# A change to a kernel

A Trainium2 kernel in Tile. Each change is traced through the code before it is run; then its result is given, and at the end why.

## The inputs

From the reference program:

~~~python
D_MODEL = 1024
BATCH = 1
SEQ = 256
DEPTH = 2
N_META = 16
N_MIXERS = 2
POOL_WINDOWS = (2, 4, 8, 16)
N_POOL_GROUPS = len(POOL_WINDOWS)
POOL_GROUP = D_MODEL // N_POOL_GROUPS
DIFF_HEAD_DIM = 64
DIFF_HEADS = D_MODEL // (2 * DIFF_HEAD_DIM)
D_FF = 256 * ((8 * D_MODEL // 3 + 255) // 256)
Q_BLOCK = 128
EPS = 1e-6
N_POOL_LAYERS = (DEPTH + 1) // 2
N_ATTN_LAYERS = DEPTH // 2
kernel_name = 'hybrid_pool_diffattn_macaron'
_drawn_inputs = setup_inputs
def setup_inputs(seed: int = 0) -> dict:
    key = jax.random.key(seed)
    ks = jax.random.split(key, 20)
    f32 = jnp.float32
    nrm = lambda k, s, sc: jax.random.normal(k, s, f32) * sc
    gain = lambda k, s: 1.0 + 0.02 * jax.random.normal(k, s, f32)
    NP, NA = N_POOL_LAYERS, N_ATTN_LAYERS
    return {
        'x': jax.random.normal(ks[0], (BATCH, SEQ, D_MODEL), f32),
        'meta_tokens': nrm(ks[1], (N_META, D_MODEL), 1.0),
        'ffn_norm_pre': gain(ks[2], (DEPTH, 2, D_MODEL)),
        'ffn_norm_post': gain(ks[3], (DEPTH, 2, D_MODEL)),
        'ffn_w1': nrm(ks[4], (DEPTH, 2, D_MODEL, D_FF), D_MODEL ** -0.5),
        'ffn_w3': nrm(ks[5], (DEPTH, 2, D_MODEL, D_FF), D_MODEL ** -0.5),
        'ffn_w2': nrm(ks[6], (DEPTH, 2, D_FF, D_MODEL), D_FF ** -0.5),
        'mix_norm_pre': gain(ks[7], (DEPTH, D_MODEL)),
        'mix_norm_post': gain(ks[8], (DEPTH, D_MODEL)),
        'pool_w': nrm(ks[9], (NP, N_POOL_GROUPS, POOL_GROUP, POOL_GROUP), POOL_GROUP ** -0.5),
        'pool_b': nrm(ks[10], (NP, N_POOL_GROUPS, POOL_GROUP), 0.01),
        'pool_scale': 1.0 + 0.1 * jax.random.normal(ks[11], (NP, D_MODEL), f32),
        'attn_w_qkv': nrm(ks[12], (NA, D_MODEL, 3 * D_MODEL), D_MODEL ** -0.5),
        'attn_w_o': nrm(ks[13], (NA, D_MODEL, D_MODEL), D_MODEL ** -0.5),
        'attn_lambda_q1': nrm(ks[14], (NA, DIFF_HEAD_DIM), 0.1),
        'attn_lambda_k1': nrm(ks[15], (NA, DIFF_HEAD_DIM), 0.1),
        'attn_lambda_q2': nrm(ks[16], (NA, DIFF_HEAD_DIM), 0.1),
        'attn_lambda_k2': nrm(ks[17], (NA, DIFF_HEAD_DIM), 0.1),
        'attn_subln': gain(ks[18], (NA, 2 * DIFF_HEAD_DIM)),
    }
def setup_inputs(seed=0):
    import zlib
    import numpy as np
    out = dict(_drawn_inputs(seed))
    spreads = {}
    factors = {'ffn_norm_post': 3.119,
     'attn_lambda_q1': 200.0,
     'attn_subln': 200.0,
     'mix_norm_pre': 3.01,
     'mix_norm_post': 3.499}
    for name, (base, spread) in spreads.items():
        noise = np.random.default_rng([zlib.crc32(name.encode()), seed]).standard_normal(out[name].shape)
        drawn = base * np.exp(spread * noise) if base else spread * noise
        out[name] = __import__('jax').numpy.asarray(drawn.astype(out[name].dtype))
    for name, factor in factors.items():
        out[name] = (out[name] * factor).astype(out[name].dtype)
    return out
~~~

## The kernel

This version passes the check below. Parts that the changes do not touch are left out, as marked.

~~~python
import math
from contextlib import ExitStack
import concourse.bass as bass
import concourse.tile as tile
from concourse import mybir
from concourse._compat import with_exitstack
from concourse.masks import make_identity
F32 = mybir.dt.float32
F32R = mybir.dt.float32r
AF = mybir.ActivationFunctionType
ALU = mybir.AluOpType
ENG = mybir.EngineType
PSUM = bass.MemoryType.PSUM
P = 128
D = 1024
NK = D // P
NMETA = 16
SEQ = 256
L = NMETA + SEQ
FF = 2816
NB = FF // P
H = 8
HD = 64
EPS = 1e-6
WINDOWS = (2, 4, 8, 16)
NEG = -3.0e38
LAMBDA_INIT = 0.8 - 0.6 * math.exp(-0.3)
UNIT = 1024
W2_CUT = (8, 7, 7)
# ... lines 30 to 39 stand in the diff
C_ALL = 113
# ... lines 41 to 47 stand in the diff
        src, n = self.units[u][:2]
        self.raws[u] = self.raw_pool.tile([P, UNIT], F32, tag="raw", name="raw")
# ... lines 50 to 56 stand in the diff
        if u == len(self.units):
            return
# ... lines 59 to 64 stand in the diff
        hi = self.pool.tile([P, UNIT], F32R, tag="whi", name="whi", bufs=WT_BUFS + 1)
        self.nc.scalar.copy(out=hi[:, :n], in_=self.raws[u][:, :n])
        self.parts[u] = [hi, None]
    def split(self, count=1):
        for _ in range(count):
            u = self.done
            if u == len(self.units):
                return
            while self.highs <= min(u + 1, len(self.units) - 1):
# ... lines 74 to 79 stand in the diff
            hi = self.parts[u][0]
            self.nc.vector.tensor_tensor(lo[:, :n], raw[:, :n], hi[:, :n].bitcast(F32), ALU.subtract)
# ... lines 82 to 94 stand in the diff
def trunk(ctx, tc, ht, w13a, w13b, w2t, w2n, wqkva, wqkv, wo, wp, vec, lamv, mask, band, fix, gpost, out):
    nc = tc.nc
    ctx.enter_context(tc.manual_schedule(engines={ENG.PE, ENG.Activation, ENG.DVE, ENG.SP}))
    const = ctx.enter_context(tc.tile_pool(name="const", bufs=1))
    act = ctx.enter_context(tc.tile_pool(name="act", bufs=1))
    raw_pool = ctx.enter_context(tc.tile_pool(name="raw", bufs=RAW_BUFS))
    wt = ctx.enter_context(tc.tile_pool(name="wt", bufs=WT_BUFS))
    tmp = ctx.enter_context(tc.tile_pool(name="tmp", bufs=2))
    units = []
    early = ExitStack()
    bands = early.enter_context(tc.tile_pool(name="bands", bufs=1, side="right")).tile([P, 4, 672], F32R, name="bands")
    def up_units(i, b):
        return [(w13b[i, b - 3, c], 1024) for c in range(2)]
    def ffn_units(i):
        units.extend((w13a[i, k], 768) for k in range(NK))
        for b in range(3, NB):
            units.extend(up_units(i, b))
            if i == 0 and b % 4 == 0 and b < 20:
                units.append((band[:, b // 4 - 1], 672, bands[:, b // 4 - 1]))
        for j in range(NK):
            at = 0
            for m in W2_CUT:
# ... lines 117 to 123 stand in the diff
    units.extend((wqkv[hh, c], 1024) for hh in range(H - 2) for c in range(3))
    units.extend((wo[j], 1024) for j in range(NK))
    units.extend((w13a[3, k], 768) for k in range(NK))
    for b in range(3, NB):
        units.extend(up_units(3, b))
        units.append((w2n[b - 3], 1024))
    units.extend((w2n[b], 1024) for b in range(NB - 3, NB))
    w = Weights(nc, raw_pool, wt, units)
    h = [act.tile([P, L], F32, name=f"h{j}", tag=f"h{j}") for j in range(NK)]
    vt = const.tile([P, C_ALL], F32, name="vt")
    nc.scalar.dma_start(out=vt, in_=vec)
    for j in range(NK):
        nc.sync.dma_start(out=h[j], in_=ht[:, j, :])
        w.load_ahead(j + 1)
    ones = const.tile([P, P], F32, name="ones")
    nc.gpsimd.memset(ones, -0.5 / D)
    ones_e = const.tile([P, P], F32, name="ones_e")
    nc.gpsimd.memset(ones_e, -0.5 / P)
    eps_c = const.tile([P, 1], F32, name="eps_c")
    nc.gpsimd.memset(eps_c, EPS)
    zero_c = const.tile([P, 1], F32, name="zero_c")
    nc.gpsimd.memset(zero_c, 0.0)
    ident = const.tile([P, P], F32, name="ident")
    make_identity(nc, ident)
    dummy = const.tile([P, 1], F32, name="dummy")
    nc.scalar.activation(out=dummy, in_=eps_c, func=AF.Abs_reciprocal_sqrt)
    half = const.tile([P, 32], F32, name="half")
# ... lines 151 to 156 stand in the diff
    def mm3(out_ap, a, b, start, stop):
        nc.tensor.matmul(out_ap, lhsT=a[0], rhs=b[0], start=start, stop=False)
        nc.tensor.matmul(out_ap, lhsT=a[1], rhs=b[0], start=False, stop=False)
        nc.tensor.matmul(out_ap, lhsT=a[0], rhs=b[1], start=False, stop=stop)
    def wcol(parts, c, n=P):
        return parts[0][:, c:c + n], parts[1][:, c:c + n]
    def xcol(x, lo, hi):
        return x[0][:, lo:hi], x[1][:, lo:hi]
    def warm(bank, operand, count, n=256):
        idle = bank()
        for _ in range(count):
            nc.tensor.matmul(idle[:, :n], lhsT=operand[:, 0:P], rhs=operand[:, 0:n], start=True, stop=True)
    def newton(out, y, s, n, off):
        t = tmp.tile([P, L], F32, tag="nt", name="nt", bufs=1)[:, :n]
        nc.vector.tensor_tensor(t, y, y, ALU.mult)
        nc.vector.scalar_tensor_tensor(t, s, off, t, ALU.add, ALU.mult)
        nc.vector.scalar_tensor_tensor(out, t, 1.5, y, ALU.add, ALU.mult)
    def rsqrt_table(s, n, eps, tag, width=L):
        y = tmp.tile([P, width], F32, tag=f"ny{tag}", name="ny", bufs=1)[:, :n]
        nc.scalar.activation(out=y, in_=s, func=AF.Abs_reciprocal_sqrt, scale=-2.0, bias=eps_c if eps else zero_c)
        return y
    def rsqrt(s, n, eps, tag, width=L, ahead=None):
        y = rsqrt_table(s, n, eps, tag, width)
        if ahead is not None:
            table(ahead, y[:, 0:1])
        newton(y, y, s, n, -0.5 * EPS if eps else 0.0)
        return y
# ... lines 184 to 193 stand in the diff
            n = self.n
            for j, (a, b) in enumerate(self.post.ab):
                t = tmp.tile([P, L], F32, tag="rt", name="rt")
                nc.vector.tensor_tensor(t[:, :n], b[:, :n], self.post.y, ALU.mult)
# ... lines 198 to 241 stand in the diff
            nc.scalar.mul(out=hi, in_=h[j], mul=g)
# ... lines 243 to 253 stand in the diff
            self.sq = [None] * NK
# ... lines 255 to 266 stand in the diff
            if bias is None:
                nc.scalar.mul(out=o, in_=y, mul=g)
            else:
                nc.scalar.activation(out=o, in_=y, func=AF.Identity, scale=g, bias=bias)
        def squared(self, j, y, scale=1.0, bias=0.0, add=True):
            n = self.n
            sq = tmp.tile([P, L], F32, tag="sq", name="sq", bufs=3)
            nc.scalar.activation(out=sq[:, :n], in_=y, func=AF.Square, scale=scale, bias=bias)
            self.sq[j] = sq
            if add and j < NK - 1:
                self.add(j)
        def add(self, j):
            n, sq = self.n, self.sq[j]
            if self.acc is None:
                self.acc = sq
            else:
                acc = tmp.tile([P, L], F32, tag="pacc", name="pacc")
                nc.vector.tensor_tensor(acc[:, :n], self.acc[:, :n], sq[:, :n], ALU.add)
                self.acc = acc
        def rms(self, bank, eps):
            n = self.n
            s = bank()
            nc.tensor.matmul(s[:, :n], lhsT=ones, rhs=self.acc[:, :n], start=True, stop=False)
            nc.tensor.matmul(s[:, :n], lhsT=ones, rhs=self.sq[NK - 1][:, :n], start=False, stop=True)
            self.s, self.off = s[:, :n], -0.5 * EPS if eps else 0.0
            self.y = rsqrt_table(self.s, n, eps, "r1")
# ... lines 293 to 299 stand in the diff
                for q, n in enumerate(spans):
                    nc.tensor.matmul(us[q][:, :n], lhsT=parts[k][a][:, q * P:(q + 1) * P], rhs=x[:, :n],
                                     start=start, stop=stop)
                start = False
        res.begin()
        ahead = sum(x is not None for x in res.hi)
# ... lines 306 to 322 stand in the diff
            self.parts = {}
        def scale(self, u1):
            a = tmp.tile([P, L], F32, tag="ua", name="ua", bufs=3)
            nc.vector.tensor_tensor(a[:, :self.n], u1[:, :self.n], self.r2[:, :self.n], ALU.mult)
            return a
        def silu(self, a):
            self.s = a
            nc.scalar.activation(out=a[:, :self.n], in_=a[:, :self.n], func=AF.Silu)
            return a
        def product(self, b, s, u3):
            n, name = self.n, f"{b}" if self.per_block else ""
            bufs = 1 if self.per_block else 5
            nc.vector.tensor_tensor(s[:, :n], u3[:, :n], s[:, :n], ALU.mult)
            hi = self.pool.tile([P, n], F32R, tag="ghi" + name, name="ghi", bufs=bufs)
            lo = self.pool.tile([P, n], F32R, tag="glo" + name, name="glo", bufs=bufs)
            nc.scalar.copy(out=hi, in_=s[:, :n])
            self.parts[b] = (hi, lo)
            self.left = (lo, s, hi)
        def low(self):
            lo, s, hi = self.left
            nc.vector.tensor_tensor(lo, s[:, :self.n], hi.bitcast(F32), ALU.subtract)
        def group(self, us):
            ss = [self.silu(self.scale(us[2 * b])) for b in range(3)]
            left = []
            for b in range(3):
                self.product(b, ss[b], us[2 * b + 1])
                left.append(self.left)
            w.refill(1)
            for self.left in left:
                self.low()
            w.refill(1)
    def ffn(i, res, ps, post):
        n = L
        def bank():
            return ps.tile([P, 512], F32, tag="bank", name="bank")
        with tc.tile_pool(name=f"ffn{i}", bufs=1, reuse_waits="tile") as gp:
# ... lines 359 to 365 stand in the diff
            gate = Gate(n, r2, gp, True)
            gate.group(us)
            for b in range(3, NB):
                u1, u3 = bank(), bank()
                for c, u in enumerate((u1, u3)):
                    parts = w.take()
                    for k in range(NK):
                        mm3(u[:, :n], wcol(parts, k * P), res.x[k], k == 0, k == NK - 1)
                    if c == 0:
                        s = gate.silu(gate.scale(u1))
                        w.refill(2)
                    else:
                        gate.product(b, s, u3)
                        w.refill(1)
                        gate.low()
            table(AF.Abs_reciprocal_sqrt, gate.s[:, 0:1])
            for j in range(NK):
                y = bank()
                b = 0
                for q, m in enumerate(W2_CUT):
                    parts = w.take()
                    for o in range(m):
                        mm3(y[:, :n], wcol(parts, o * P), gate.parts[b], b == 0, b == NB - 1)
                        b += 1
                    if j < NK - 1 or q == 0:
                        w.refill(2)
                post.squared(j, y[:, :n])
                if j < NK - 1:
                    post.scaled(j, y[:, :n])
                    post.first(j)
            post.rms(bank, False)
            post.scaled(NK - 1, y[:, :n])
    def pool_mix(res, ps, post):
        def bank():
            return ps.tile([P, 512], F32, tag="bank", name="bank")
        tok = ((0, P), (P, 2 * P), (2 * P, L))
        rows = (P, P, NMETA)
        z = [[bank() for _ in rows] for _ in range(2)]
# ... lines 404 to 465 stand in the diff
        def bank():
            return bank_of[0]()
        o_parts = [None] * H
        st = {}
        def evac_q(hh, q):
            qf = ap.tile([P, SEQ], F32, tag="qf", name="qf", bufs=3)
            nc.vector.tensor_tensor(qf, q[:, :SEQ], st["r2"][:, :SEQ], ALU.mult)
            st[hh] = {"q": qf}
        def evac_k(hh, k):
            kf = ap.tile([P, L], F32, tag="kf", name="kf", bufs=3)
            nc.vector.tensor_tensor(kf[:, NMETA:], k[:, :SEQ], st["r2"][:, :SEQ], ALU.mult)
            nc.vector.tensor_tensor(kf[:, :NMETA], k[:, SEQ:L], st["r2"][:, SEQ:L], ALU.mult)
# ... lines 478 to 482 left out
        def scores(hh):
            qf, kf = st[hh]["q"], st[hh]["k"]
            out_s = []
            for c in range(2):
                rows = slice(c * HD, (c + 1) * HD)
                b = bank()
                nc.tensor.matmul(b[:, 0:144], lhsT=qf[rows, :P], rhs=kf[rows, :144], start=True, stop=True)
                nc.tensor.matmul(b[:, 144:144 + L], lhsT=qf[rows, P:], rhs=kf[rows, :], start=True, stop=True)
                out_s.append(b)
            return out_s
        def vtrans(hh):
            vf = st[hh]["v"]
            b = bank()
# ... lines 496 to 500 left out
            for c, m in ((0, P), (1, P), (2, 16)):
                nc.scalar.mul(out=vh[:m, c * P:(c + 1) * P], in_=b[:m, c * P:(c + 1) * P], mul=rc[:m, c:c + 1])
            st[hh]["vh"] = vh
        def softmax_max(hh, sb):
            mx = ap.tile([P, 4], F32, tag="mx", name="mx")
            es = []
            for c in range(2):
                for i, (s, m, n) in enumerate(((sb[c][:, 0:144], mask_t[:, 128:L], 144), (sb[c][:, 144:144 + L], mask_t, L))):
                    t = ap.tile([P, n], F32, tag=f"sc{c}{i}", name="sc")
                    nc.vector.tensor_tensor_reduce(out=t, in0=s, in1=m, scale=1.0, scalar=NEG, op0=ALU.add, op1=ALU.max,
                                                   accum_out=mx[:, 2 * c + i:2 * c + i + 1])
                    es.append(t)
            nc.vector.tensor_scalar(mx, mx, -(HD ** -0.5), None, ALU.mult)
# ... lines 514 to 521 left out
        def softmax_mix(hh):
            es, sm = st[hh]["es"][0], st[hh]["sm"]
            nc.vector.reciprocal(sm, sm)
            at = []
            for i in range(2):
                nc.vector.tensor_scalar(es[2 + i], es[2 + i], sm[:, 2 + i:3 + i], nlam, ALU.mult, ALU.mult)
            for i, n in ((0, 144), (1, L)):
                a = ap.tile([P, n], F32, tag=f"a{i}", name="a", bufs=3)
                nc.vector.scalar_tensor_tensor(a, es[i], sm[:, i:i + 1], es[2 + i], ALU.mult, ALU.add)
                at.append(a)
            st[hh]["a"] = at
        def atrans(hh):
            a0, a1 = st[hh]["a"]
            b1, b2 = bank(), bank()
# ... lines 536 to 540 left out
            at = ap.tile([P, 3 * P], F32, tag="at", name="at")
            am = ap.tile([16, 2 * P], F32, tag="am", name="am")
            nc.scalar.copy(out=at, in_=b1[:, 0:3 * P])
            nc.scalar.copy(out=am, in_=b2[:16, 0:2 * P])
            st[hh]["at"] = (at, am)
        def mix(hh):
            vh = st[hh]["vh"]
            at, am = st[hh]["at"]
            o = bank()
            nc.tensor.matmul(o[:, 0:256], lhsT=vh[:, 0:P], rhs=at[:, 0:256], start=True, stop=False)
            nc.tensor.matmul(o[:, P:256], lhsT=vh[:, P:2 * P], rhs=at[:, 256:384], start=False, stop=False)
            nc.tensor.matmul(o[:, 0:256], lhsT=vh[:16, 2 * P:3 * P], rhs=am, start=False, stop=True)
            sq = ap.tile([P, SEQ], F32, tag="osq", name="osq")
            nc.scalar.activation(out=sq, in_=o[:, :SEQ], func=AF.Square)
            st[hh]["o"] = (o, sq)
        def norm(hh):
            n = SEQ
            o, sq = st[hh]["o"]
            s = bank()
            nc.tensor.matmul(s[:, :n], lhsT=ones_e, rhs=sq, start=True, stop=True)
            y = ap.tile([P, SEQ], F32, tag="oy", name="oy")
            nc.scalar.activation(out=y, in_=s[:, :n], func=AF.Ln, scale=-2.0, bias=eps_c)
            nc.scalar.activation(out=y, in_=y, func=AF.Exp, scale=-0.5)
            st[hh]["n"] = (s, y)
        def scale_o(hh):
            n = SEQ
# ... lines 567 to 569 left out
            of = ap.tile([P, SEQ], F32, tag="of", name="of")
            nc.vector.scalar_tensor_tensor(of, o[:, :SEQ], subg, y, ALU.mult, ALU.mult)
            hi = ap.tile([P, SEQ], F32R, tag=f"ohi{hh}", name="ohi", bufs=1)
            lo = ap.tile([P, SEQ], F32R, tag=f"olo{hh}", name="olo", bufs=1)
            nc.scalar.copy(out=hi, in_=of)
            nc.vector.tensor_tensor(lo, of, hi.bitcast(F32), ALU.subtract)
            o_parts[hh] = (hi, lo)
        us = [bank() for _ in range(6)]
        spans = [SEQ, L, L] * 2
        s2 = bank()
        nc.vector.memset(s2[:, 300:303], 0.0)
        def sums():
            nc.tensor.matmul(s2[:, :L], lhsT=ones, rhs=res.acc, start=True, stop=True)
# ... lines 583 to 589 stand in the diff
        nc.vector.tensor_tensor(lp, lam_t[:, 0::2, :], lam_t[:, 1::2, :], ALU.mult)
        nc.vector.tensor_reduce(ls, lp, mybir.AxisListType.X, ALU.add)
        nc.scalar.activation(out=ls, in_=ls, func=AF.Exp)
        nc.vector.tensor_tensor(nlam, ls[:, 1:2], ls[:, 0:1], ALU.subtract)
        nc.vector.tensor_scalar(nlam, nlam, -LAMBDA_INIT, None, ALU.add)
        for hh in range(2):
            evac_q(hh, us[3 * hh])
            evac_k(hh, us[3 * hh + 1])
            evac_v(hh, us[3 * hh + 2])
        def project(c):
            n = SEQ if c == 0 else L
            b = bank()
            parts = w.take()
            for k in range(NK):
                mm3(b[:, :n], wcol(parts, k * P), xcol(res.x[k], 0, n), k == 0, k == NK - 1)
            return b
        evac_q(2, project(0))
        w.refill(1)
# ... lines 608 to 617 left out
        w.refill(1)
# ... lines 619 to 622 left out
        w.refill(2)
        softmax_exp(2)
        softmax_mix(1)
        mixed = {3: (0,), 4: (1,), 5: (2, 3), 6: (4,), 7: (5,)}
        ready = ()
        for hh in range(3, H):
            q = project(0)
            for m in ready:
                scale_o(m)
            evac_q(hh, q)
# ... lines 633 to 641 stand in the diff
            w.refill(2)
            evac_v(hh, project(2))
            for m in ready:
                mix(m)
            sb = scores(hh)
            vtrans(hh)
            softmax_max(hh, sb)
# ... lines 649 to 653 left out
        softmax_mix(H - 1)
        return o_parts, (atrans, mix, norm, scale_o)
    def attn_out(o_parts, steps, pu, py, post, bank_of):
        atrans, mix, norm, scale_o = steps
        bank_of[0] = lambda: pu.tile([P, 512], F32, tag="u", name="u")
        n = SEQ
        ys, parts = [], []
        for j in range(4):
            ys.append(py.tile([P, 512], F32, tag="y", name="y"))
            parts.append(w.take())
        def heads(j, lo, hi):
            for hh in range(lo, hi):
                mm3(ys[j][:, :n], wcol(parts[j], hh * P), o_parts[hh], hh == 0, hh == H - 1)
# ... lines 667 to 678 left out
        for lo in (5, 6):
            for j in range(4):
                heads(j, lo, lo + 1)
        w.refill(2, held=4)
        for j in range(NK):
            if j >= 4:
                ys.append(py.tile([P, 512], F32, tag="y", name="y"))
                parts.append(w.take())
                heads(j, 0, 7)
            heads(j, 7, 8)
            post.squared(j, ys[j][:, :n])
            if j < NK - 1:
                post.scaled(j, ys[j][:, :n])
                post.first(j)
                w.refill(1, held=max(0, 3 - j))
            if j == 5:
                table(AF.Abs_reciprocal_sqrt, post.bt[5][:, 0:1])
        post.rms(bank_of[0], True)
        post.scaled(NK - 1, ys[NK - 1][:, :n])
    def last_ffn(res, fp, pu, py):
        n = SEQ
# ... lines 700 to 703 left out
        gp = fp.tile([P, D], F32, name="gp")
        nc.sync.dma_start(out=gp, in_=gpost)
        us = [ubank() for _ in range(4)] + [ybank() for _ in range(2)]
        s2 = ybank()
        def sums():
            nc.tensor.matmul(s2[:, :n], lhsT=ones, rhs=res.acc[:, :n], start=True, stop=True)
# ... lines 710 to 716 stand in the diff
        gate = Gate(n, r2, fp, False)
        gate.group(us)
        gs = gate.parts
        hn = [fp.tile([P, D], F32, name=f"hn{t}", tag=f"hn{t}") for t in range(2)]
        def down(b):
            parts = w.take()
            g = gs.pop(b)
            for t in range(2):
                for d in range(2):
                    mm3(ys[t][d], xcol(g, t * P, (t + 1) * P), wcol(parts, d * 512, 512), b == 0, b == NB - 1)
        for b in range(3, NB):
            u1, u3 = ybank() if b == 3 else ubank(), ubank()
            for c, u in enumerate((u1, u3)):
                parts = w.take()
                for k in range(NK):
                    mm3(u[:, :n], wcol(parts, k * P), xcol(res.x[k], 0, n), k == 0, k == NK - 1)
                if c == 0:
                    s = gate.silu(gate.scale(u1))
                    w.refill(2)
                else:
                    gate.product(b, s, u3)
                    w.refill(1)
                    gate.low()
            if b == 3:
                ys = [[ybank(), ybank()] for _ in range(2)]
            down(b - 3)
            w.refill(1)
# ... lines 744 to 750 left out
        last = [(w.take(), gs.pop(b)) for b in range(NB - 3, NB)]
        for t in range(2):
            ms = fp.tile([P, 2], F32, tag="ms", name="ms", bufs=2)
            yg = fp.tile([P, D], F32, tag="yg", name="yg", bufs=2)
            junk = fp.tile([P, 512], F32, tag="junk", name="junk", bufs=2)
            o = fp.tile([P, D], F32, tag="o", name="o", bufs=2)
            for d in range(2):
                y = ys[t][d]
                for q, (parts, g) in enumerate(last):
                    mm3(y, xcol(g, t * P, (t + 1) * P), wcol(parts, d * 512, 512), False, q == 2)
                nc.scalar.activation(out=junk, in_=y, func=AF.Square, scale=1.0 / 32.0, accum_out=ms[:, d:d + 1])
                if d == 0:
                    part = fp.tile([P, 1], F32, tag="part", name="part", bufs=2)
                    nc.vector.tensor_tensor(part, ms[:, 0:1], epsb[:, t:t + 1], ALU.add)
                else:
# ... lines 766 to 768 left out
                    nc.scalar.activation(out=r, in_=ms[:, 1:2], func=AF.Abs_reciprocal_sqrt, bias=part)
                    nc.vector.tensor_scalar(v, ms[:, 1:2], part, -0.5, ALU.add, ALU.mult)
                c = slice(d * 512, (d + 1) * 512)
                nc.vector.scalar_tensor_tensor(yg[:, c], y, 0.5, gp[:, c], ALU.mult, ALU.mult)
            nc.vector.scalar_tensor_tensor(q, r, r, v, ALU.mult, ALU.mult)
            nc.vector.scalar_tensor_tensor(r, q, 1.5, r, ALU.add, ALU.mult)
            for q, (c0, c1) in enumerate(((0, 512), (512, 768), (768, 1024))):
                nc.vector.scalar_tensor_tensor(o[:, c0:c1], yg[:, c0:c1], r, hn[t][:, c0:c1], ALU.mult, ALU.add)
                (nc.scalar if t and q == 1 else nc.sync).dma_start(out=out[t, :, c0:c1], in_=o[:, c0:c1])
    nc.vector.tensor_scalar(half, vt[:, C_FPOST:C_FPOST + 32], 0.5, None, ALU.mult)
# ... lines 779 to 802 stand in the diff
        nc.sync.dma_start(out=mask_t, in_=mask)
        lam_t = ap.tile([P, 4, HD], F32, name="lam_t", bufs=1)
        nc.sync.dma_start(out=lam_t, in_=lamv)
        lp = ap.tile([P, 2, HD], F32, name="lp", bufs=1)
        ls = ap.tile([P, 2], F32, name="ls", bufs=1)
        nlam = ap.tile([P, 1], F32, name="nlam", bufs=1)
        bank_of = [lambda: ps.tile([P, 512], F32, tag="bank", name="bank")]
        o_parts, steps = attention(res, ap, mask_t, nlam, (lam_t, lp, ls), bank_of)
    with tc.tile_pool(name="pu", bufs=4, space=PSUM, reuse_waits="tile") as pu, \
            tc.tile_pool(name="py", bufs=4, space=PSUM, reuse_waits="tile") as py:
        attn_out(o_parts, steps, pu, py, post, bank_of)
        late.close()
        with tc.tile_pool(name="ffn3", bufs=1, reuse_waits="tile") as fp:
            last_ffn(Residual(post, C_FPRE + 24), fp, pu, py)
def _layout(x, meta_tokens, ffn_norm_pre, ffn_norm_post, ffn_w1, ffn_w3, ffn_w2, mix_norm_pre, mix_norm_post,
# ... lines 818 to 831 left out
    r["w2n"] = c(w2.reshape(4, NB, P, D)[3])
    qkv = np.asarray(attn_w_qkv)[0].reshape(NK, P, 3, H, P)
    r["wqkva"] = c(qkv[:, :, :, :2].transpose(0, 1, 3, 2, 4)).reshape(NK, P, 6 * P)
    r["wqkv"] = c(qkv[:, :, :, 2:].transpose(3, 2, 1, 0, 4)).reshape(H - 2, 3, P, NK * P)
    r["wo"] = c(np.asarray(attn_w_o)[0].reshape(H, P, NK, P).transpose(2, 1, 0, 3)).reshape(NK, P, H * P)
    r["wp"] = c(np.asarray(pool_w)[0].reshape(2, 2, 2, P, 256).transpose(0, 3, 1, 2, 4)).reshape(2, P, 1024)
# ... lines 838 to 844 left out
    t = np.arange(NMETA)
# ... lines 846 to 849 left out
    d = np.concatenate([np.arange(NMETA, L), t])[None, None, :] - t[:, None, None]
    width = np.minimum(t + 1, win[0, :, :])[None].transpose(2, 1, 0)
    ends = np.zeros((P, 4, L))
    ends[:NMETA] = np.where((d >= 0) & (d < win), 1.0 / win, 0.0) - np.where(d == 0, width / win, 0.0)
# ... lines 854 to 857 left out
def kernel(**inputs):
# ... lines 859 to 865 left out
    for name, a in laid.items():
        arrays[f"in_{name}"] = a
        args.append(nc.dram_tensor(f"in_{name}", a.shape, mybir.dt.from_np(a.dtype), kind="ExternalInput").ap())
    args.append(nc.dram_tensor("out_0", (2, P, D), F32, kind="ExternalOutput").ap())
# ... lines 870 to 874 left out
~~~

## The check

Each version is built for the chip and then run in the instruction-level simulator with its race detector on. The run must end, and the outputs must be finite and agree with the reference within bounds. A version can fail by a data race, a semaphore race, a deadlock, NaN or inf, wrong values, a read of memory that it has not written, or a refusal by the build. The simulator fills memory that was never written with NaN and refuses most reads of bytes that still belong to an earlier tile. Tile gives a tile its slot at its first write; tiles of one tag take their slots in the order in which the code first writes them, while other ready work may be reordered; a deadlock over slots is found when the kernel is built.

## Change 1, to the kernel above

~~~diff
--- before.py
+++ after.py
@@ -30,10 +30,15 @@
 RAW_BUFS = 6
 WT_BUFS = 8
 SLACK = 1
-EARLY = 3
-AHEAD = 1
-WARM = 3
-ROT = 0
+LATE = 2
+AHEAD = (0, 1, 1, 1, 1)
+ORDER = [(0, 1, 2, 3, 4, 5, 6, 7)] * 5
+WARM = 24
+WARM0 = 16
+WARM2 = 16
+WARM3 = 16
+MACT = 0
+EVAC = ((0, 0, 512), (1, 0, 512))
 REFILL_POOL = (6, 7)
 REFILL = [[0, 0, 0, 0, 1, 1, 2, 2]] * 5
 C_FPRE, C_FPOST, C_MPRE, C_MPOST, C_PB, C_PS, C_SUB = 0, 32, 64, 80, 96, 104, 112
@@ -41,7 +46,7 @@
 class Weights:
     def __init__(self, nc, raw_pool, pool, units):
         self.nc, self.raw_pool, self.pool, self.units = nc, raw_pool, pool, units
-        self.raws, self.parts = {}, {}
+        self.raws, self.parts, self.whole = {}, {}, []
         self.loaded = self.highs = self.done = self.used = 0
     def _load(self):
         u = self.loaded
@@ -50,7 +55,8 @@
         self.nc.sync.dma_start(out=self.raws[u][:, :n], in_=src)
         self.loaded += 1
     def load_ahead(self, upto=10 ** 9):
-        while self.loaded < min(len(self.units), self.done + RAW_BUFS, upto):
+        first = min(self.whole + [self.done])
+        while self.loaded < min(len(self.units), first + RAW_BUFS, upto):
             self._load()
     def _high(self):
         u = self.highs
@@ -59,6 +65,8 @@
         self.load_ahead()
         n = self.units[u][1]
         self.highs += 1
+        if self.units[u][2:] == (None,):
+            return
         if len(self.units[u]) > 2:
             self.nc.scalar.copy(out=self.units[u][2], in_=self.raws[u][:, :n])
             return
@@ -74,6 +82,9 @@
                 self._high()
             raw, n = self.raws.pop(u), self.units[u][1]
             self.done += 1
+            if self.units[u][2:] == (None,):
+                self.whole.append(u)
+                self.parts[u] = raw
             if len(self.units[u]) > 2:
                 continue
             lo = self.pool.tile([P, UNIT], F32R, tag="wlo", name="wlo")
@@ -82,13 +93,16 @@
             self.parts[u][1] = lo
             self.load_ahead()
     def take(self):
-        while len(self.units[self.used]) > 2:
+        while len(self.units[self.used]) > 2 and self.units[self.used][2] is not None:
             self.used += 1
         u = self.used
         while self.done <= u:
             self.split()
         self.used += 1
         return self.parts.pop(u)
+    def release(self):
+        self.whole = []
+        self.load_ahead()
     def refill(self, limit=1, held=0):
         self.split(max(0, min(limit, self.used - held + WT_BUFS - SLACK - self.done)))
 @with_exitstack
@@ -117,7 +131,7 @@
                 units.append((w2t[i, j, :, at * P:(at + m) * P], m * P))
                 at += m
     ffn_units(0)
-    units.extend((wp[u], 1024) for u in range(2))
+    units.extend((wp[u], 1024, None) for u in range(2))
     ffn_units(1)
     ffn_units(2)
     units.extend((wqkva[k], 768) for k in range(NK))
@@ -151,6 +165,7 @@
     pbs = const.tile([P, NK], F32, name="pbs")
     psg = const.tile([P, NK], F32, name="psg")
     subg = const.tile([P, 1], F32, name="subg")
+    pfirst = const.tile([P, 2 * NK], F32, name="pfirst")
     pbg = const.tile([P, NK], F32, name="pbg")
     fix_t = const.tile([P, 4, NMETA], F32, name="fix_t")
     nc.gpsimd.dma_start(out=fix_t, in_=fix)
@@ -184,10 +199,11 @@
     def table(func, src):
         nc.scalar.activation(out=dummy, in_=src, func=func)
     class Residual:
-        def __init__(self, post, gcol):
-            self.post, self.g = post, gcol
+        def __init__(self, post, gcol, whole=False):
+            self.post, self.g, self.whole = post, gcol, whole
+            self.t = self.sq = None
             self.n = post.n if post else L
-            self.sq = [None] * NK
+            self.acc = None
             self.x = [None] * NK
             self.hi = [None] * NK
         def begin(self):
@@ -198,44 +214,47 @@
                 self.hi[j] = act.tile([P, L], F32R, tag=f"xhi{j}", name="xhi")
                 nc.vector.tensor_tensor(self.hi[j][:, :n], a[:, :n], t[:, :n], ALU.add)
             self.post.refine()
-            self.product(0)
         def product(self, j):
             n = self.n
             t = tmp.tile([P, L], F32, tag="rt", name="rt")
             nc.vector.tensor_tensor(t[:, :n], self.post.bt[j][:, :n], self.post.r[:, :n], ALU.mult)
             self.t = t
-        def tile(self, j):
+        def tile(self, j, after=None):
+            if self.t is None:
+                self.product(j)
             n, g = self.n, vt[:, self.g + j:self.g + j + 1]
             hj = h[j][:, :n]
             nc.vector.tensor_tensor(hj, hj, self.t[:, :n], ALU.add)
             hi = self.hi[j]
             if hi is None:
-                hi = act.tile([P, L], F32R, tag=f"xhi{j}", name="xhi")
+                hi = act.tile([P, L], F32 if self.whole else F32R, tag=f"xhi{j}", name="xhi")
                 nc.scalar.mul(out=hi[:, :n], in_=hj, mul=g)
             sq = tmp.tile([P, L], F32, tag="rsq", name="rsq", bufs=3)
             nc.scalar.activation(out=sq[:, :n], in_=hj, func=AF.Square)
-            self.sq[j] = sq
-            if j < NK - 1:
-                self.product(j + 1)
-            if j:
-                self.square(j - 1)
-            lo = act.tile([P, L], F32R, tag=f"xlo{j}", name="xlo")
-            nc.vector.scalar_tensor_tensor(lo[:, :n], hj, g, hi[:, :n].bitcast(F32), ALU.mult, ALU.subtract)
-            if j == NK - 1:
-                self.square(j)
+            self.t = None
+            if after is not None:
+                self.product(after)
+                self.flush()
+            self.sq = sq
+            lo = None
+            if not self.whole:
+                lo = act.tile([P, L], F32R, tag=f"xlo{j}", name="xlo")
+                nc.vector.scalar_tensor_tensor(lo[:, :n], hj, g, hi[:, :n].bitcast(F32), ALU.mult, ALU.subtract)
+            if after is None:
+                self.flush()
             self.x[j] = (hi, lo)
-        def square(self, j):
-            n = self.n
-            if j == 0:
+        def flush(self):
+            n, sq, self.sq = self.n, self.sq, None
+            if self.acc is None or sq is None:
+                self.acc = sq
                 return
             acc = tmp.tile([P, L], F32, tag="acc", name="acc")
-            prev = self.sq[0] if j == 1 else self.acc
-            nc.vector.tensor_tensor(acc[:, :n], prev[:, :n], self.sq[j][:, :n], ALU.add)
+            nc.vector.tensor_tensor(acc[:, :n], self.acc[:, :n], sq[:, :n], ALU.add)
             self.acc = acc
     class Start(Residual):
         def begin(self):
             pass
-        def tile(self, j):
+        def tile(self, j, after=None):
             hi = act.tile([P, L], F32R, tag=f"xhi{j}", name="xhi")
             lo = act.tile([P, L], F32R, tag=f"xlo{j}", name="xlo")
             g = vt[:, self.g + j:self.g + j + 1]
@@ -243,11 +262,11 @@
             nc.vector.scalar_tensor_tensor(lo, h[j], g, hi.bitcast(F32), ALU.mult, ALU.subtract)
             sq = tmp.tile([P, L], F32, tag="rsq", name="rsq", bufs=3)
             nc.scalar.activation(out=sq, in_=h[j], func=AF.Square)
-            self.sq[j] = sq
+            self.sq = sq
             self.x[j] = (hi, lo)
-            self.square(j)
+            self.flush()
     class Post:
-        def __init__(self, n, gains, next_gain, ahead=AHEAD):
+        def __init__(self, n, gains, next_gain, ahead):
             self.n, self.gains, self.next, self.ahead, self.acc = n, gains, next_gain, ahead, None
             self.ab = []
             self.bt = [None] * NK
@@ -255,12 +274,20 @@
         def first(self, j):
             if j >= self.ahead:
                 return
-            n, g = self.n, vt[:, self.next + j:self.next + j + 1]
+            self.old(j)
+            n = self.n
+            b = act.tile([P, L], F32, tag=f"xhi{j}", name="b")
+            nc.scalar.mul(out=b[:, :n], in_=self.bt[j][:, :n], mul=vt[:, self.next + j:self.next + j + 1])
+            self.ab[j][1] = b
+        def old(self, j):
+            n = self.n
             a = act.tile([P, L], F32, tag=f"xlo{j}", name="a")
+            nc.scalar.mul(out=a[:, :n], in_=h[j][:, :n], mul=vt[:, self.next + j:self.next + j + 1])
+            self.ab.append([a, None])
+        def new(self, j, y, gain, bias):
             b = act.tile([P, L], F32, tag=f"xhi{j}", name="b")
-            nc.scalar.mul(out=a[:, :n], in_=h[j][:, :n], mul=g)
-            nc.scalar.mul(out=b[:, :n], in_=self.bt[j][:, :n], mul=g)
-            self.ab.append((a, b))
+            nc.scalar.activation(out=b[:, :self.n], in_=y, func=AF.Identity, scale=gain, bias=bias)
+            self.ab[j][1] = b
         def scaled(self, j, y, bias=None):
             self.bt[j] = act.tile([P, L], F32, tag=f"bt{j}", name="bt")
             o, g = self.bt[j][:, :self.n], self.gains[:, j:j + 1]
@@ -293,7 +320,7 @@
         def refine(self):
             self.r = tmp.tile([P, L], F32, tag="r1", name="r1", bufs=1)
             newton(self.r[:, :self.n], self.y, self.s, self.n, self.off)
-    def first_blocks(res, us, spans, sums, refill):
+    def first_blocks(res, us, spans, sums, refill, order):
         parts = {}
         def go(k, pairs, start=False, stop=False):
             for a, x in pairs:
@@ -306,17 +333,21 @@
         for k in range(ahead):
             parts[k] = w.take()
             go(k, [(0, res.hi[k]), (1, res.hi[k])], start=k == 0)
-        for k in range(NK):
-            res.tile(k)
+        for i, k in enumerate(order):
+            last = i == NK - 1
+            res.tile(k, None if last else order[i + 1])
             hi, lo = res.x[k]
             if k >= ahead:
                 parts[k] = w.take()
                 go(k, [(0, hi)], start=k == 0)
-                if k == NK - 1:
+                if last:
                     sums()
                 go(k, [(1, hi)])
-            go(k, [(0, lo)], stop=k == NK - 1)
-            w.refill(refill[k])
+            elif last:
+                sums()
+            go(k, [(0, lo)], stop=last)
+            left = [t for t in range(ahead) if t not in order[:i + 1]]
+            w.refill(refill[i], held=len(parts) - left[0] if left else 0)
     class Gate:
         def __init__(self, n, r2, pool, per_block):
             self.n, self.r2, self.pool, self.per_block = n, r2, pool, per_block
@@ -359,7 +390,7 @@
             us = [bank() for _ in range(6)]
             s2 = bank()
             first_blocks(res, us, [n] * 6,
-                         lambda: nc.tensor.matmul(s2[:, :n], lhsT=ones, rhs=res.acc, start=True, stop=True), REFILL[i])
+                         lambda: nc.tensor.matmul(s2[:, :n], lhsT=ones, rhs=res.acc, start=True, stop=True), REFILL[i], ORDER[i])
             r2 = rsqrt(s2[:, :n], n, True, "r2", ahead=AF.Silu)
             post.acc = tmp.tile([P, L], F32, tag="pacc", name="pacc")
             nc.vector.tensor_scalar(post.acc, s2[:, :n], -0.5 * EPS, -2.0 * EPS * D / P, ALU.add, ALU.mult)
@@ -404,62 +435,67 @@
         sums = bank()[:, 0:3]
         idle = bank()
         nc.vector.memset(sums, 0.0)
+        warm(lambda: idle, bands[:, 0], WARM0)
         res.begin()
         def inner(g, kc):
             for ti, m in enumerate(rows):
-                x = xcol(res.x[2 * g + kc], *tok[ti])
-                mm3(z[g // 2][ti][:m, (g % 2) * 256:(g % 2 + 1) * 256], x,
-                    wcol(parts, ((g % 2) * 2 + kc) * 256, 256), kc == 0, kc == 1)
+                nc.tensor.matmul(z[g // 2][ti][:m, (g % 2) * 256:(g % 2 + 1) * 256],
+                                 lhsT=res.x[2 * g + kc][0][:, tok[ti][0]:tok[ti][1]],
+                                 rhs=wraw[:, ((g % 2) * 2 + kc) * 256:((g % 2) * 2 + kc + 1) * 256],
+                                 start=kc == 0, stop=kc == 1)
         for j in range(NK):
-            res.tile(j)
+            res.tile(j, j + 1 if j < NK - 1 else None)
             if j % 4 == 0:
-                parts = w.take()
-            inner(j // 2, 0) if j % 2 == 0 else None
-            if j == NK - 1:
-                for ti, m in enumerate(rows):
-                    nc.tensor.matmul(sums[:m, ti:ti + 1], lhsT=res.acc[:, tok[ti][0]:tok[ti][1]], rhs=ones[:, 0:1],
-                                     start=True, stop=True)
-            inner(j // 2, 1) if j % 2 else None
-            warm(lambda: idle, parts[0], WARM)
+                wraw = w.take()
+            if j < NK - LATE:
+                inner(j // 2, j % 2)
+        for ti, m in enumerate(rows):
+            nc.tensor.matmul(sums[:m, ti:ti + 1], lhsT=res.acc[:, tok[ti][0]:tok[ti][1]], rhs=ones[:, 0:1],
+                             start=True, stop=True)
+        for j in range(post.ahead):
+            post.old(j)
+        for j in range(NK - LATE, NK):
+            inner(j // 2, j % 2)
         r2 = rsqrt(sums, 3, True, "rc", 3)
-        warm(lambda: idle, parts[0], 24)
+        warm(lambda: idle, bands[:, 0], WARM)
+        w.release()
         with tc.tile_pool(name="poolw", bufs=1, reuse_waits="tile") as pw:
-            zs = []
-            for q in range(2):
-                row = []
-                for ti, m in enumerate(rows):
-                    zhi = pw.tile([P, 512], F32R, tag=f"zhi{q}{ti}", name="zhi")
-                    zlo = pw.tile([P, 512], F32R, tag=f"zlo{q}{ti}", name="zlo")
-                    nc.scalar.mul(out=zhi[:m], in_=z[q][ti][:m], mul=r2[:m, ti:ti + 1])
-                    nc.vector.scalar_tensor_tensor(zlo[:m], z[q][ti][:m], r2[:m, ti:ti + 1], zhi[:m].bitcast(F32),
-                                                   ALU.mult, ALU.subtract)
-                    row.append((zhi, zlo))
-                zs.append(row)
+            zs = [[pw.tile([P, D], F32R, tag=f"zhi{ti}", name="zhi"), pw.tile([P, D], F32R, tag=f"zlo{ti}", name="zlo")]
+                  for ti in range(2)]
+            zm = pw.tile([P, D], F32, tag="zm", name="zm")
+            for q, c0, c1 in EVAC:
+                at = slice(q * 512 + c0, q * 512 + c1)
+                for ti in range(2):
+                    hi, lo = zs[ti]
+                    nc.scalar.mul(out=hi[:, at], in_=z[q][ti][:, c0:c1], mul=r2[:, ti:ti + 1])
+                    nc.vector.scalar_tensor_tensor(lo[:, at], z[q][ti][:, c0:c1], r2[:, ti:ti + 1],
+                                                   hi[:, at].bitcast(F32), ALU.mult, ALU.subtract)
+                (nc.scalar if MACT else nc.vector).mul(out=zm[:NMETA, at], in_=z[q][2][:NMETA, c0:c1], mul=r2[:NMETA, 2:3]) if MACT else nc.vector.tensor_scalar(zm[:NMETA, at], z[q][2][:NMETA, c0:c1], r2[:NMETA, 2:3], None, ALU.mult)
             ys = []
             for j in range(NK):
                 y = bank()
                 ys.append(y)
                 g = j // 2
-                c = (j % 4) * P
-                for ti, m in enumerate(rows):
-                    at, n = ((P, L), (0, SEQ), (400, L))[ti]
+                c = slice(j * P, (j + 1) * P)
+                for ti in range(2):
+                    at, n = ((P, L), (0, SEQ))[ti]
                     for part in range(2):
-                        nc.tensor.matmul(y[:, :n], lhsT=zs[j // 4][ti][part][:m, c:c + P], rhs=bands[:m, g, at:at + n],
-                                         start=ti == 0 and part == 0, stop=ti == 2 and part == 1)
+                        nc.tensor.matmul(y[:, :n], lhsT=zs[ti][part][:, c], rhs=bands[:, g, at:at + n],
+                                         start=ti == 0 and part == 0, stop=False)
+                nc.tensor.matmul(y[:, :L], lhsT=zm[:NMETA, c], rhs=bands[:NMETA, g, 400:400 + L].bitcast(F32),
+                                 start=False, stop=True)
                 nc.vector.tensor_tensor(y[:, SEQ:L], y[:, SEQ:L], fix_t[:, g, :], ALU.mult)
                 post.squared(j, y[:, :L], vt[:, C_PS + j:C_PS + j + 1], pbs[:, j:j + 1], add=False)
                 if j:
                     post.add(j - 1)
-                if j < EARLY:
-                    post.scaled(j, y[:, :L], pbg[:, j:j + 1])
-                if j < EARLY:
-                    post.first(j)
                 if j in REFILL_POOL:
                     w.refill(1)
-            warm(bank, zs[0][0][0], 36)
+            for j in range(post.ahead):
+                post.new(j, ys[j][:, :L], pfirst[:, j:j + 1], pfirst[:, NK + j:NK + j + 1])
+            warm(bank, zs[0][0], WARM2)
             post.rms(bank, True)
-            warm(bank, zs[0][0][0], 16)
-            for j in range(EARLY, NK):
+            warm(bank, zs[0][0], WARM3)
+            for j in range(NK):
                 post.scaled(j, ys[j][:, :L], pbg[:, j:j + 1])
     def attention(res, ap, mask_t, nlam, lam, bank_of):
         lam_t, lp, ls = lam
@@ -583,7 +619,7 @@
             for ti, m in enumerate((P, P, NMETA)):
                 nc.tensor.matmul(s2[:m, 300 + ti:301 + ti], lhsT=res.acc[:, ti * P:ti * P + m], rhs=ones[:, 0:1],
                                  start=True, stop=True)
-        first_blocks(res, us, spans, sums, REFILL[3])
+        first_blocks(res, us, spans, sums, REFILL[3], ORDER[3])
         st["r2"] = rsqrt(s2[:, :L], L, True, "r2")
         st["rc"] = rsqrt(s2[:, 300:303], 3, True, "rc", 3)
         nc.scalar.preload_act_table_set("natural_log_exp_and_others")
@@ -633,9 +669,6 @@
             w.refill(1)
             softmax_mix(hh - 1)
             evac_k(hh, project(1))
-            if hh == H - 1:
-                for _ in range(ROT):
-                    bank()
             ready = mixed[hh]
             for m in ready:
                 atrans(m)
@@ -710,7 +743,7 @@
             for t in range(2):
                 nc.tensor.matmul(s2[:, 300 + t:301 + t], lhsT=res.acc[:, t * P:(t + 1) * P], rhs=ones[:, 0:1],
                                  start=True, stop=True)
-        first_blocks(res, us, [n] * 6, sums, REFILL[4])
+        first_blocks(res, us, [n] * 6, sums, REFILL[4], ORDER[4])
         r2 = rsqrt(s2[:, :n], n, True, "r2", ahead=AF.Silu)
         epsb = fp.tile([P, 2], F32, name="epsb")
         nc.vector.tensor_scalar(epsb, s2[:, 300:302], -0.5 * EPS, -2.0 * EPS, ALU.add, ALU.mult)
@@ -779,24 +812,26 @@
     mp0, mp1 = C_MPOST, C_MPOST + NK
     with tc.tile_pool(name="ps", bufs=8, space=PSUM) as ps:
         warm(lambda: ps.tile([P, 512], F32, tag="bank", name="bank"), ones, 11, P)
-        post = Post(L, half[:, 0:8], C_MPRE, 0)
+        post = Post(L, half[:, 0:8], C_MPRE, AHEAD[0])
         ffn(0, Start(None, C_FPRE), ps, post)
         nc.vector.tensor_tensor(pbs, vt[:, C_PB:C_PB + NK], vt[:, C_PS:C_PS + NK], ALU.mult)
         nc.vector.tensor_tensor(psg, vt[:, C_PS:C_PS + NK], vt[:, mp0:mp1], ALU.mult)
         nc.vector.tensor_tensor(pbg, pbs, vt[:, mp0:mp1], ALU.mult)
+        nc.vector.tensor_tensor(pfirst[:, :NK], psg, vt[:, C_FPRE + 8:C_FPRE + 16], ALU.mult)
+        nc.vector.tensor_tensor(pfirst[:, NK:], pbg, vt[:, C_FPRE + 8:C_FPRE + 16], ALU.mult)
         nc.vector.tensor_scalar(subg, vt[:, C_SUB:C_SUB + 1], 1.0 - LAMBDA_INIT, None, ALU.mult)
-        res = Residual(post, C_MPRE)
-        post = Post(L, psg, C_FPRE + 8)
+        res = Residual(post, C_MPRE, whole=True)
+        post = Post(L, psg, C_FPRE + 8, AHEAD[1])
         pool_mix(res, ps, post)
         early.close()
         res = Residual(post, C_FPRE + 8)
-        post = Post(L, half[:, 8:16], C_FPRE + 16)
+        post = Post(L, half[:, 8:16], C_FPRE + 16, AHEAD[2])
         ffn(1, res, ps, post)
         res = Residual(post, C_FPRE + 16)
-        post = Post(L, half[:, 16:24], C_MPRE + 8)
+        post = Post(L, half[:, 16:24], C_MPRE + 8, AHEAD[3])
         ffn(2, res, ps, post)
         res = Residual(post, C_MPRE + 8)
-        post = Post(SEQ, vt[:, mp1:mp1 + NK], C_FPRE + 24)
+        post = Post(SEQ, vt[:, mp1:mp1 + NK], C_FPRE + 24, AHEAD[4])
         late = ExitStack()
         ap = late.enter_context(tc.tile_pool(name="attn", bufs=2, reuse_waits="tile"))
         mask_t = ap.tile([P, L], F32, name="mask_t", bufs=1)
~~~

### Trace

1. The hunks, in the diff's order.
 - Constants: `EARLY` and `ROT` go. `LATE`, a per-layer `AHEAD`, `ORDER`, the warm counts and `EVAC` come in.
 - `Weights`: `whole` units stay in their `raw` slot (tag `raw`, 6 slots) until `release()`. They get no `whi` or `wlo`.
 - `wp` units become `(wp[u], 1024, None)`.
 - `pfirst` is new: [P,16] F32, 64 bytes per partition.
 - `Residual`: `tile(j, after)`, `flush` in place of `square`, and `whole` gives an F32 `xhi` with no `xlo`.
 - `Post`: `first` is split into `old` and `new` (tags `xlo{j}`, `xhi{j}`).
 - `first_blocks`: an order argument, and a `held` count in the refill.
 - `pool_mix`: plain F32 inner matmuls, a warm before `begin`, `zs` merged, `zm` F32, and all `post.scaled` calls moved behind `post.rms`.
 - Attention drops the `ROT` loop. Call sites pass `ORDER` and `AHEAD`.

2. Weight prefetch. Let w0 be the index of the first `wp` unit. Does a prefetch reach a raw that was not loaded? While w0 is in `whole`, `load_ahead` stops at w0+6, exclusive. The last refill of ffn 0 is at j=7, q=0, where used = w0-2. The limit `self.used - held + WT_BUFS - SLACK - self.done` gives done <= w0-2+7 = w0+5. The last split there is u = w0+4, whose `_high` calls go to w0+5, which is loaded. The two takes at q=1 and q=2 have no refill, so it fits exactly. In `pool_mix` the two takes return the raws. No refill comes before `w.release()`, after which first = w0+5 and loads run to w0+10, so w0+5..w0+10 fill six slots. The old raws' last readers are inner matmuls printed before that. Closed.

3. Skipping in `take`. A band unit has index 2 not None and is skipped. A `wp` unit has None and is taken. `_high` returns before touching `whi`, and `split` sets `self.parts[u] = raw` before `take` pops it. Closed.

4. Operands of the inner matmuls. `res.x[..][0]` is F32 from `nc.scalar.mul(out=hi[:, :n], in_=hj, mul=g)`, and `wraw` is F32 from a DMA, so the types agree. `res.hi` is None for every j because `AHEAD[0]` is 0. Output is 256 columns of a bank. Groups in one bank run one after the other: g=2 ends at j=5, and g=3 starts at j=6 after the loop. The Trainium skill's PSUM page says a `first_mm` matmul clears the bits of the whole bank, and no open group is harmed. `zm` rows 0..15 are written before `zm[:NMETA, c]` is read, and `bands[...].bitcast(F32)` matches it. Closed.

5. `warm(lambda: idle, bands[:, 0], WARM0)`. `bands[:, 0]` is filled by the unit with b=4 of ffn 0, well before. z (6), `sums` and `idle` make 8 banks of `ps`. The earlier `s` bank of ffn 0 is read last by `refine` in `res.begin()`, before the first z write. Closed.

6. `flush` counts. Is every square added?
 - tile(0, 1): flush sees sq None, acc stays None, `self.sq` = sq0.
 - tile(1, 2): acc = sq0, `self.sq` = sq1.
 - tile(4, 5): acc gains sq3, `self.sq` = sq4.
 - tile(6, 7): acc gains sq5, `self.sq` = sq6.
 - tile(7, None): the guarded `self.flush()` is skipped, `self.sq = sq` overwrites sq6 with sq7, and the closing flush adds sq7.

 So sq6 is never added, where the old code called `self.square(j - 1)` and then `self.square(j)`. Every `Residual` sum lacks one tile of eight, making the rsqrt about 7% large on average. `Start` flushes every tile and is sound. The post norms absorb part of a uniform scale, but SiLU and the softmax do not. This is a value fault if the run gets that far.

7. Banks at the end of `pool_mix`. Tag `bank` has 8 slots (`bufs=8`), which is all of PSUM. Earlier tenants z, `sums` and `idle` finish with the evacuation, `rsqrt` and the warm, so `ys[0]`..`ys[7]` take all 8 slots. Who reads each `ys[j]` last? Inside the loop: the `fix_t` multiply and `post.squared`. After it: `post.new(0)` for j=0 only, since `AHEAD[1]` is 1. Last: `for j in range(NK): post.scaled(j, ys[j][:, :L], ...)`, which reads y on ScalarE. So no `ys` tile can be released before its `post.scaled`.

8. The next bank is `warm(bank, zs[0][0], WARM2)`, which calls `bank()` and writes it at once by a matmul. That is a ninth live tile. Could a slot come free without it?
 - PE: the warm matmuls wait for a `ys` slot. Behind them come the `rms` matmuls into `s`.
 - ScalarE: `post.rms` issues `rsqrt_table(self.s, ...)`, which reads `s`. Behind it come the `post.scaled` calls that release `ys`.

 The cycle is: warm matmul needs `scaled(0)`. `scaled(0)` follows `rsqrt_table` on ScalarE. `rsqrt_table` needs the `s` matmuls. Those follow the warm on PE.

9. Could the scheduler lift `post.scaled` ahead of `rsqrt_table`, since it does not depend on `s`? The kernel enters `tc.manual_schedule(engines={ENG.PE, ENG.Activation, ENG.DVE, ENG.SP})`, which names both PE and Activation, so the written order is read as binding there. Dropping the warm would not help either: `s = bank()` in `rms` also needs a ninth slot. The old code had `post.scaled` for `j < EARLY` with `EARLY = 3` inside the loop, releasing three banks for exactly three new tiles: a warm, `s`, and a warm. The change removed those releases and kept the three allocations.

10. Remaining places.
 - `new` writes `b` under `xhi0`, whose previous tenant was read by inner(0). `old` writes `xlo0`, free because `whole` makes no `xlo`. `self.ab` entries are two-element lists and unpack as before.
 - `first_blocks` with an identity order and ahead 1 gives `left` empty from i=0, so held is 0. The `ahead` path's `elif last` is not reached at ahead 1.
 - `pfirst` is written from `psg`, `pbg` and `vt` before `pool_mix`. `poolw` shrinks from 24 KiB to 20 KiB.

 All closed.

11. Weighing. The bank cycle in steps 7 to 9 is met when the build places the slots, before any value exists. It holds on every order that keeps PE and ScalarE as written. The lost sq6 would show only in a run that ends, so wrong values rank second, and become the outcome if ScalarE work could be reordered. The forecast is a deadlock over PSUM slots in `pool_mix`.

Verdict before the run: it deadlocks (chance of passing: 3 in 100).

### Result

The version deadlocked.

~~~text
DeadlockException: Deadlock detected!
Tile bank_2821 (needed by I-2822, InstMatmult from kernel.py::183) is waiting for a slot of tag 'bank' (without tag= or offset=, a tile's tag is its name) of pool 'ps' (bufs=8); all of that tag's slots are held by bank_2723, bank_2732, bank_2741, bank_2752, bank_2763, bank_2774, bank_2785, bank_2802.
Tile raw_3042 (needed by I-3043, InstDMACopy from kernel.py::55) is waiting for a slot of tag 'raw' (without tag= or offset=, a tile's tag is its name) of pool 'raw' (bufs=6); all of that tag's slots are held by raw_2697, raw_2699, raw_2701, raw_2703, raw_2800, raw_2817.
If the tiles on a line above must be live at the same time, raise bufs= for their tag or give some of them another tag.
  line 905, in kernel: with _tile.TileContext(nc) as tc:
~~~

## Trying a fix

Steps 7 to 9 found this fault: bank_2821 is the WARM2 tile, and the eight holders, bank_2723 to bank_2802, are `ys`. A repair must scale some tiles before `warm`. raw_3042 waits behind that cycle. The lost square of step 6 is mended as well.

~~~diff
--- before.py
+++ after.py
@@ -235,5 +235,5 @@
             if after is not None:
                 self.product(after)
-                self.flush()
+            self.flush()
             self.sq = sq
             lo = None
@@ -493,8 +493,10 @@
             for j in range(post.ahead):
                 post.new(j, ys[j][:, :L], pfirst[:, j:j + 1], pfirst[:, NK + j:NK + j + 1])
+            for j in range(3):
+                post.scaled(j, ys[j][:, :L], pbg[:, j:j + 1])
             warm(bank, zs[0][0], WARM2)
             post.rms(bank, True)
             warm(bank, zs[0][0], WARM3)
-            for j in range(NK):
+            for j in range(3, NK):
                 post.scaled(j, ys[j][:, :L], pbg[:, j:j + 1])
     def attention(res, ap, mask_t, nlam, lam, bank_of):
~~~

Three `post.scaled` calls now precede `rsqrt_table` on ScalarE and need nothing from the warm, so three slots come free for the two warm tiles and `s`. The unconditional flush adds square 6 before square 7 replaces it; three `rsq` slots still suffice. The raw wait should clear with the cycle. What remains is a fault later in the kernel, or in left-out lines, that the deadlock hid; a pass is likely. Chance of passing: 86 in 100.

The patched version passed the check.

The run confirms that the build places every slot and that the outputs agree with the reference; the patched version was not run on a chip. The patch cures the fault. Five of the eight scalings stood behind `post.rms` before the change; the patch brings the three that the change moved there back in front of it, after the loop rather than inside it. "must scale some tiles before `warm`" is too strict: it is enough that they precede `rsqrt_table` on ScalarE. Neither hunk was tested alone.

## Why change 1 failed

The rule, which the message states, is that a tile waits while all slots of its tag are held. With the engine order fixed by `tc.manual_schedule`, such a wait is a deadlock when the releasing reads stand behind work that needs the new tile. Before the change, `EARLY = 3` protected these lines.

The second fault's rule comes from the code: a pending square has to be added before `self.sq` is overwritten, as `self.square(j - 1)` did. Its effect alone was not run.

On a chip. The build stops while the instructions are being ordered, so no program exists and nothing reaches a chip.

The trace in hindsight. The forecast was right. Steps 7 and 8 decided it. Step 1 is wrong that all `post.scaled` calls moved behind `post.rms`: only the three of `EARLY` moved, as step 9 has it. Step 9 rested on reading `tc.manual_schedule` as binding the written order; the result supports that reading, since a lifted `post.scaled` would have freed a slot and the build still stopped on this wait. The trace did not foresee the second waiting line, raw_3042. Its held slots agree with step 2: four tiles, raw_2697 to raw_2703, fit the loads at `w.release()`, and raw_2800 and raw_2817 fit the two refills at `REFILL_POOL = (6, 7)`. That wait is gone in the patched version, which leaves the weight queue as it was, so it was a consequence of the bank cycle. Step 6's lost square was not reached by the first run; the patched version corrects it.

To carry over. When a change moves the last reads of a tag's tiles later, count the tiles live at the next first write of that tag against `bufs`, and check whether the releasing reads stand, in a fixed engine order, behind work that needs the new tile.
